# A change to a kernel

A Trainium2 kernel in Tile. Each change is traced through the code before it is run; then its result is given, and at the end why.

## The inputs

From the reference program:

~~~python
D_MODEL = 1024
BATCH = 1
SEQ = 512
DEPTH = 2
D_NSA = 512
D_LRU = 512
D_CONV = 512
D_MIX = D_NSA + D_LRU + D_CONV
HEAD_DIM = 64
N_HEADS = D_NSA // HEAD_DIM
N_KV = 2
N_REP = N_HEADS // N_KV
KV_W = N_KV * HEAD_DIM
L_CMP = 32
S_CMP = 16
CMP_HIDDEN = 256
L_SLC = 64
K_SEL = 16
WINDOW = 512
Q_BLOCK = 128
N_BRANCH = 3
ROPE_THETA = 10000.0
LRU_BLOCKS = 8
LRU_BLOCK_W = D_LRU // LRU_BLOCKS
LRU_CONV = 4
LRU_C = 8.0
CONV_K = 31
EPS = 1e-6
NEG = -1e30
FORCE = 1e4
COL_SIZES = (D_NSA, KV_W, KV_W, KV_W, KV_W, KV_W, KV_W, N_HEADS * N_BRANCH,
             D_NSA, D_LRU, D_LRU, D_CONV, D_CONV, D_CONV)
N_IN = D_NSA * 2 + KV_W * 6 + N_HEADS * N_BRANCH + D_LRU * 2 + D_CONV * 3
kernel_name = "hybrid_nsa_rglru_conformer_parallel"
_drawn_inputs = setup_inputs
def setup_inputs(seed: int = 0) -> dict:
    key = jax.random.key(seed)
    ks = jax.random.split(key, 24)
    f32 = jnp.float32
    nrm = lambda k, shape, s: jax.random.normal(k, shape, f32) * s
    u = jax.random.uniform(ks[13], (DEPTH, D_LRU), f32, 0.9, 0.999)
    sg = u ** (1.0 / LRU_C)
    lam = jnp.log(sg / (1.0 - sg))
    return {
        "x": jax.random.normal(ks[0], (BATCH, SEQ, D_MODEL), f32),
        "positions": jnp.broadcast_to(jnp.arange(SEQ, dtype=jnp.int32), (BATCH, SEQ)),
        "norm_g": 1.0 + nrm(ks[1], (DEPTH, D_MODEL), 0.02),
        "w_in": nrm(ks[2], (DEPTH, D_MODEL, N_IN), D_MODEL ** -0.5),
        "b_gate": nrm(ks[3], (DEPTH, N_HEADS * N_BRANCH), 0.02),
        "cmp_pos": nrm(ks[4], (DEPTH, 2, L_CMP, HEAD_DIM), 0.02),
        "cmp_w1": nrm(ks[5], (DEPTH, 2, L_CMP * HEAD_DIM, CMP_HIDDEN), (L_CMP * HEAD_DIM) ** -0.5),
        "cmp_w2": nrm(ks[6], (DEPTH, 2, CMP_HIDDEN, HEAD_DIM), CMP_HIDDEN ** -0.5),
        "lru_conv_w": nrm(ks[7], (DEPTH, LRU_CONV, D_LRU), LRU_CONV ** -0.5),
        "lru_conv_b": nrm(ks[8], (DEPTH, D_LRU), 0.02),
        "lru_w_a": nrm(ks[9], (DEPTH, LRU_BLOCKS, LRU_BLOCK_W, LRU_BLOCK_W), LRU_BLOCK_W ** -0.5),
        "lru_b_a": nrm(ks[10], (DEPTH, D_LRU), 0.02),
        "lru_w_i": nrm(ks[11], (DEPTH, LRU_BLOCKS, LRU_BLOCK_W, LRU_BLOCK_W), LRU_BLOCK_W ** -0.5),
        "lru_b_i": nrm(ks[12], (DEPTH, D_LRU), 0.02),
        "lru_lam": lam,
        "conv_dw_w": nrm(ks[14], (DEPTH, CONV_K, D_CONV), CONV_K ** -0.5),
        "conv_dw_b": nrm(ks[15], (DEPTH, D_CONV), 0.02),
        "conv_ln_g": 1.0 + nrm(ks[16], (DEPTH, D_CONV), 0.02),
        "conv_ln_b": nrm(ks[17], (DEPTH, D_CONV), 0.02),
        "conv_w_pw2": nrm(ks[18], (DEPTH, D_CONV, D_CONV), D_CONV ** -0.5),
        "w_out": nrm(ks[19], (DEPTH, D_MIX, D_MODEL), D_MIX ** -0.5),
        "final_g": 1.0 + nrm(ks[20], (D_MODEL,), 0.02),
    }
def setup_inputs(seed=0):
    import zlib
    import numpy as np
    out = dict(_drawn_inputs(seed))
    spreads = {}
    factors = {'norm_g': 4.4,
     'b_gate': 8.0,
     'cmp_pos': 8.0,
     'lru_b_a': 22.215,
     'lru_b_i': 8.0,
     'conv_dw_b': 4.775,
     'conv_ln_g': 8.0,
     'conv_ln_b': 8.0,
     'final_g': 8.762}
    for name, (base, spread) in spreads.items():
        noise = np.random.default_rng([zlib.crc32(name.encode()), seed]).standard_normal(out[name].shape)
        drawn = base * np.exp(spread * noise) if base else spread * noise
        out[name] = __import__('jax').numpy.asarray(drawn.astype(out[name].dtype))
    for name, factor in factors.items():
        out[name] = (out[name] * factor).astype(out[name].dtype)
    return out
~~~

## The kernel

This version passes the check below. Parts that the changes do not touch are left out, as marked.

~~~python
from contextlib import ExitStack
from types import SimpleNamespace
import concourse.bass as bass
import concourse.tile as tile
from concourse import mybir
from concourse._compat import with_exitstack
F32 = mybir.dt.float32
F32R = mybir.dt.float32r
BF16 = mybir.dt.bfloat16
I32 = mybir.dt.int32
AF = mybir.ActivationFunctionType
OP = mybir.AluOpType
AX = mybir.AxisListType
T = 512
DM = 1024
DEPTH = 2
NIN = 4376
EPS = 1e-6
BIG = 1e30
COL = dict(q=0, k_c=512, v_c=640, k_s=768, v_s=896, k_w=1024, v_w=1152, z_nsa=1304, u_lru=1816, z_lru=2328,
           glu_a=2840, glu_b=3352, z_conv=3864)
TWO_PI = 6.283185307179586
def split_two_pi():
    import numpy as np
    parts, rest = [], TWO_PI
    for _ in range(3):
        m = np.float32(rest)
        bits = np.array([m], np.float32).view(np.uint32) & np.uint32(0xFFFFF000)
        p = float(bits.view(np.float32)[0])
        parts.append(p)
        rest -= p
    return parts
LAST_ROWS = "s10 c s00 r30 s01 r20 d r10 t00 o0 t01 s11 v00 v01 r21 L N2 t10 W t11 r31 N3 o1 v10 v11 T2 r11 N1 r01 " \
            "T3 r00 N0 V2 T1 V3 T0 V1 V0"
START = "q3 c3 e3 p30 p31 q2 c2 w0 e2 t30 p20 t31 q1 p21 c1 w1 e1 t20 p10 t21 q0 p11 c0 w2 e0 t10 p00 t11 p01 t00 t01"
@with_exitstack
def tile_hybrid_trunk(ctx, tc, x_in, positions, norm_g, w_in, b_gate, cmp_pos, cmp_w1, cmp_w2, lru_conv_w,
                      lru_conv_b, lru_w_a, lru_b_a, lru_w_i, lru_b_i, lru_lam, conv_dw_w, conv_dw_b, conv_ln_g,
                      conv_ln_b, conv_w_pw2, w_out, final_g, inv_freq, out):
    nc = tc.nc
    ctx.enter_context(nc.allow_non_contiguous_dma(reason="small parameter vectors"))
    V, S, G, PE, SP = nc.vector, nc.scalar, nc.gpsimd, nc.tensor, nc.sync
    const = ctx.enter_context(tc.tile_pool(name="const", bufs=1))
    main = ctx.enter_context(tc.tile_pool(name="main", bufs=1))
    wpool = ctx.enter_context(tc.tile_pool(name="wpool", bufs=2))
    work = ctx.enter_context(tc.tile_pool(name="work", bufs=2))
    psum = ctx.enter_context(tc.tile_pool(name="psum", bufs=2, space=bass.MemoryType.PSUM))
    TAGS = dict(h=4, p=10, P=4, t=16)
    def big(name, dt=F32, tag="t"):
        return main.tile([128, 512], dt, name=name, tag=tag, bufs=TAGS[tag])
    def pair(name, dt=F32):
        return main.tile([128, 2, 512], dt, name=name, tag="p", bufs=TAGS["p"])
    def quad(name):
        return main.tile([128, 4, 512], F32R, name=name, tag="h", bufs=TAGS["h"])
    ident = const.tile([128, 128], F32, name="ident")
    identb = const.tile([128, 128], BF16, name="identb")
    zeros, one = (lambda z: (z[:, :192], z[0:1, 384:]))(big("zeros"))
    ones = const.tile([128, 1], F32, name="ones")
    mask = const.tile([128, 512], BF16, name="mask")
    maskb = mask[:, 384:]
    cmask = const.tile([128, 4, 32], BF16, name="cmask")
    seen = const.tile([128, 1], F32, name="seen")
# ... lines 63 to 65 left out
    power = const.tile([128, 1], F32, name="power")
# ... lines 67 to 76 left out
    fold = const.tile([124, 2, 32], F32, name="fold")
# ... lines 78 to 82 left out
    vcz = const.tile([128, 2, 2, 64], F32R, name="vcz")
    G.memset(vcz.bitcast(F32), 0.0)
    saved = [tc.dram_tile([128, 2, 512], F32, name=f"xs{t}") for t in range(4)]
    def load_x(l, X, order):
        for t in order:
            X[t] = pair(f"x{t}")
            SP.dma_start(out=X[t], in_=saved[t] if l else x_in[0, t * 128:(t + 1) * 128, :].rearrange(
                "p (a c) -> p a c", a=2))
        return X
    ctab = const.tile([128, 512], F32, name="ctab")
    stab = const.tile([128, 512], F32, name="stab")
    def rope_tables():
        c1, c2, c3 = split_two_pi()
        inv = const.tile([128, 2], F32, name="inv")
        SP.dma_start(out=inv, in_=inv_freq)
        pi = big("pi", I32)
        SP.dma_start(out=pi, in_=bass.AP(tensor=positions.tensor, offset=positions.offset, ap=[[0, 128], [1, 512]]))
        ang = big("ang")
        V.tensor_copy(ang, pi)
        V.tensor_scalar(ang, ang, inv[:, 0:1], None, op0=OP.mult)
        ki = big("ki", I32)
        V.tensor_scalar(ki, ang, 1.0 / TWO_PI, None, op0=OP.mult)
        kf = big("kf")
        V.tensor_copy(kf, ki)
        khi = big("khi", I32)
        V.tensor_scalar(khi, ki, 12, 12, op0=OP.arith_shift_right, op1=OP.arith_shift_left)
        kh = big("kh")
        V.tensor_copy(kh, khi)
        kl = big("kl")
        V.tensor_tensor(kl, kf, kh, op=OP.subtract)
        for c in (c1, c2, c3):
            for k in (kh, kl):
                V.scalar_tensor_tensor(ang, k, -c, ang, op0=OP.mult, op1=OP.add)
        V.tensor_scalar(ang, ang, 3.1415925, -3.1415925, op0=OP.min, op1=OP.max)
        S.activation(stab, ang, AF.Sin)
        V.tensor_scalar(stab, stab, inv[:, 1:2], None, op0=OP.mult)
        S.activation(ctab, ang, AF.Sin, scale=0.5)
        V.tensor_tensor(ctab, ctab, ctab, op=OP.mult)
        V.tensor_scalar(ctab, ctab, -2.0, 1.0, op0=OP.mult, op1=OP.add)
    def cast(out, in_):
        S.copy(out, in_)
    def lower(out, in_, hi, eng=None):
        (eng or V).tensor_tensor(out, in_, hi.bitcast(F32), op=OP.subtract)
    def raw_tile():
        return wpool.tile([128, 2048], F32, name="raw", tag="raw", bufs=2)
    def w_cols(l, *cols, rows=(0, 8)):
        k0, nk = rows
        n = sum(c[1] for c in cols)
        r = raw_tile()[:, :nk * n].rearrange("p (k c) -> p k c", k=nk)
        o = 0
        for c, m in cols:
            SP.dma_start(out=r[:, :, o:o + m],
                         in_=w_in[l, k0 * 128:(k0 + nk) * 128, c:c + m].rearrange("(k p) c -> p k c", p=128))
            o += m
        return r
    def w_tiles(l, name):
        for a in range(2):
            r = w_cols(l, (COL[name] + a * 256, 256))
            for i in range(2):
                yield w_pair(r, i * 128)
    def w_split(src, into=None):
        if into:
            hi, lo = into
        else:
            hi = wpool.tile([128, 1024], F32R, name="whi", tag="whi", bufs=3)
            lo = wpool.tile([128, 1024], F32R, name="wlo", tag="wlo", bufs=3)
            hi, lo = (w.rearrange("p (k c) -> p k c", k=src.shape[1]) for w in (hi, lo))
        cast(hi, src)
        lower(lo, src, hi)
        return hi, lo
    def w_pair(r, c0):
        parts = w_split(r[:, :, c0:c0 + 128])
        return [[part[:, k, :] for k in range(8)] for part in parts]
    turn = [0]
    def acc(wide=False):
        turn[0] += 1
        if wide and turn[0] % 2:
            return psum.tile([128, 512], F32, name="acc", tag="ps", bufs=3)
        return psum.tile([128, 512], F32, name="acc", tag="acc", bufs=2)
    def proj(Hh, Hl, w):
        p = acc(True)
        hi, lo = w
        n = 0
        for k in range(8):
            for w, h in ((hi, Hh), (hi, Hl), (lo, Hh)):
                PE.matmul(p, w[k], h[k], start=n == 0, stop=n == 23)
                n += 1
        return p
    def root_seed(y, v4):
        s = work.tile([128, 2], F32, name="nw", tag="nw", bufs=4)
        G.tensor_tensor(y, v4, power, op=OP.pow)
        V.tensor_scalar(s[:, 0:1], v4, -1.0, None, op0=OP.mult)
        return s
    def root_step(y, s):
        V.scalar_tensor_tensor(s[:, 1:2], y, s[:, 0:1], y, op0=OP.mult, op1=OP.mult)
        V.scalar_tensor_tensor(y, s[:, 1:2], 3.0, y, op0=OP.add, op1=OP.mult)
    def rsqrt(y, v4):
        root_step(y, root_seed(y, v4))
    def rms_norm(x, gb, name, last=False):
        y = pair(name)
        ss = work.tile([128, 4], F32, name="ss", tag="ss", bufs=4)
# ... lines 184 to 196 left out
    def load_g(ap):
        g = pair("g")
        SP.dma_start(out=g, in_=bass.AP(tensor=ap.tensor, offset=ap.offset, ap=[[0, 128], [512, 2], [1, 512]]))
        return g
    def opening(l, X):
# ... lines 202 to 204 left out
        WV, wv, hs, ss, sd = [None] * 8, [], {}, {}, {}
        def load_wv(*rows):
            wv.append(w_cols(l, (COL["v_s"], 128), (COL["v_w"], 152), rows=rows))
        def load_bg():
            o.bg = work.tile([128, 24], F32, name="bg", tag="bg", bufs=1)
            SP.dma_start(out=o.bg, in_=bass.AP(tensor=b_gate.tensor, offset=b_gate[l].offset, ap=[[0, 128], [1, 24]]))
        def loads():
            load_wv(0, 6)
            load_wv(6, 2)
            o.gb = load_g(norm_g[l])
            load_bg()
        def turned(t, n):
            p = psum.tile([128, 4, 128], F32, name="pt", tag="tr", bufs=2)
            for k in range(4):
                PE.transpose(p[:, k, :], hs[t][:, n, k * 128:(k + 1) * 128], ident)
            sl = slice(t * 128, (t + 1) * 128)
            o.last = [S.copy(H2[0][n][:, :, sl], p),
                      V.tensor_tensor(H2[1][n][:, :, sl], p, H2[0][n][:, :, sl].bitcast(F32), op=OP.subtract)]
        def value_weights(j):
            n = 3 if j < 2 else 2
            src = wv[j][:, :n] if len(wv) == 3 else wv[j // 2][:, 3 * j % 6:3 * j % 6 + n, :]
            hi, lo = (main.tile([128, 4 if j == 2 else 2, 512], F32R, name="wv",
                                tag=(f"kh{j}", f"kl{j}")[w] if j < 2 else f"qs{w}", bufs=1) for w in range(2))
            hi, lo = (w.rearrange("p a b -> p (a b)")[:, :n * 280].rearrange("p (k c) -> p k c", k=n) for w in (hi, lo))
            cast(hi, src)
            lower(lo, src, hi)
            WV[3 * j:3 * j + n] = [(hi[:, k], lo[:, k]) for k in range(n)]
        def norm(t):
            SP.dma_start(out=saved[t], in_=X[t])
            hs[t] = rms_norm(X[t], o.gb, "hnat", t == 0)
        def values(t):
            p = acc()
            sl = slice(t * 128, (t + 1) * 128)
            m = 0
            for k in range(8):
                for w, h in ((WV[k][0], o.Hh), (WV[k][0], o.Hl), (WV[k][1], o.Hh)):
                    PE.matmul(p[:, 0:280], h[k][:, sl], w, start=m == 0, stop=m == 23)
                    m += 1
            v = main.tile([128, 4, 2, 64], F32R, name="vv", tag="vv", bufs=4)
            pv = p[:, 0:256].rearrange("p (b d) -> p b d", b=4)
            S.copy(v[:, :, 0, :], pv)
            V.tensor_tensor(v[:, :, 1, :], pv, v[:, :, 0, :].bitcast(F32), op=OP.subtract)
            o.VV[t] = v
            gt = main.tile([128, 24], F32, name="gt", tag="gt", bufs=4)
            V.tensor_tensor(gt, p[:, 256:280], o.bg, op=OP.add)
            S.activation(gt, gt, AF.Tanh, scale=0.5)
            V.tensor_scalar(gt, gt, 0.5, 0.5, op0=OP.mult, op1=OP.add)
            o.GT[t] = gt
        def turned_tile(t):
            for n in range(2):
                turned(t, n)
        def weights():
            for j in range(3):
                value_weights(j)
# ... lines 259 to 270 left out
        gp = [psum.tile([128, 512], F32, name="acc", tag="ps", bufs=3) for n in range(2)]
        for n in range(2):
            PE.matmul(gp[n], one, grow[:, n * 512:(n + 1) * 512], start=True, stop=True)
        def squares(t):
            hs[t] = pair("hnat")
            ss[t] = work.tile([128, 4], F32, name="ss", tag="ss", bufs=4)
            S.activation(hs[t], X[t], AF.Square, accum_out=ss[t][:, 0:1])
        def seed(t):
            V.tensor_scalar(ss[t][:, 3:4], ss[t][:, 0:1], 4.0 / DM, 4.0 * EPS, op0=OP.mult, op1=OP.add)
            sd[t] = root_seed(ss[t][:, 2:3], ss[t][:, 3:4])
        def product(t, n):
            V.scalar_tensor_tensor(hs[t][:, n], X[t][:, n], ss[t][:, 2:3], gp[n], op0=OP.mult, op1=OP.mult)
        steps = dict(q=squares, c=seed, e=lambda t: root_step(ss[t][:, 2:3], sd[t]), p=product, t=turned, w=value_weights)
        with tc.manual_schedule(engines={mybir.EngineType.Activation, mybir.EngineType.DVE}):
            for step in START.split():
                steps[step[0]](*map(int, step[1:]))
        for t in (3, 2, 1, 0):
            values(t)
        return o
    def layer(l, X, o):
        Hh, Hl, VV, GT = o.Hh, o.Hl, o.VV, o.GT
        def chan(name, src2d, n):
            t = main.tile([128, 4, n], F32, name=name, tag=name, bufs=1)
            nat = big("nat")
            SP.dma_start(out=nat[:n], in_=src2d)
            p = psum.tile([128, 4, 32], F32, name="pt", tag="tr", bufs=2)
            for ct in range(4):
                PE.transpose(p[:, ct, :n], nat[:n, ct * 128:(ct + 1) * 128], ident[:n, :n])
            V.tensor_copy(t, p[:, :, :n])
            return t
        dww = chan("dww", conv_dw_w[l], 31)
        V.tensor_scalar(dww, dww, 0.5, None, op0=OP.mult)
        prm = main.tile([128, 4, 16], F32, name="prm", tag="prm", bufs=1)
        nat = big("nat")
        for i, a in enumerate((conv_dw_b, conv_ln_g, conv_ln_b, lru_conv_b, lru_b_a, lru_b_i, lru_lam)):
            SP.dma_start(out=nat[i:i + 1], in_=a[l:l + 1, :])
        SP.dma_start(out=nat[7:11], in_=lru_conv_w[l])
        pp = psum.tile([128, 4, 32], F32, name="pt", tag="tr", bufs=2)
        for ct in range(4):
            PE.transpose(pp[:, ct, :11], nat[:11, ct * 128:(ct + 1) * 128], ident[:11, :11])
        V.tensor_copy(prm[:, :, :11], pp[:, :, :11])
        DWB, LNG, LNB, LCB, LBA, LBI, LAM, LCW, CA, CN, HBA, HBI = 0, 1, 2, 3, 4, 5, 6, 7, 11, 12, 13, 14
        sp = work.tile([128, 4, 6], F32, name="sp", tag="sp", bufs=1)
        lam = prm[:, :, LAM]
        V.tensor_scalar(sp[:, :, 0], lam, -1.0, None, op0=OP.mult)
        V.tensor_tensor(sp[:, :, 1], lam, sp[:, :, 0], op=OP.min)
        S.activation(sp[:, :, 1], sp[:, :, 1], AF.Exp)
        V.tensor_scalar(sp[:, :, 2], sp[:, :, 1], 2.0, None, op0=OP.add)
        V.reciprocal(sp[:, :, 2], sp[:, :, 2])
        V.tensor_tensor(sp[:, :, 1], sp[:, :, 1], sp[:, :, 2], op=OP.mult)
        V.tensor_tensor(sp[:, :, 2], sp[:, :, 1], sp[:, :, 1], op=OP.mult)
        V.tensor_scalar(sp[:, :, 3], sp[:, :, 2], 1.0 / 17, None, op0=OP.mult)
        for c in (15, 13, 11, 9, 7, 5, 3):
            V.scalar_tensor_tensor(sp[:, :, 3], sp[:, :, 3], 1.0 / c, sp[:, :, 2], op0=OP.add, op1=OP.mult)
        V.scalar_tensor_tensor(sp[:, :, 3], sp[:, :, 3], 1.0, sp[:, :, 1], op0=OP.add, op1=OP.mult)
        V.tensor_scalar(sp[:, :, 4], sp[:, :, 0], 0.0, None, op0=OP.max)
        V.scalar_tensor_tensor(sp[:, :, 5], sp[:, :, 3], 2.0, sp[:, :, 4], op0=OP.mult, op1=OP.add)
        V.tensor_scalar(prm[:, :, CA], sp[:, :, 5], -4.0, None, op0=OP.mult)
        V.tensor_scalar(prm[:, :, CN], sp[:, :, 5], 4.0, None, op0=OP.mult)
        SG, CONV, KV, KH, KL, XC, R, IG, HL, QS, ZN, ML32, ZC, NT, SW, ML, MC = ([] for _ in range(17))
        MN = {}
        wab = []
        def conv_taps(ct, taps):
            u, a = CONV[ct]
            for j in taps:
                s = 30 - j
                V.scalar_tensor_tensor(a[:, s:], u[:, :T - s], dww[:, ct, j:j + 1], a[:, s:], op0=OP.mult, op1=OP.add)
        def halves(p, u, us, scale):
            S.activation(u, p, AF.Copy, scale=scale)
            for b in range(4):
                c = b ^ 1
                S.copy(us[b * 32:b * 32 + 32], u[c * 32:c * 32 + 32])
            V.tensor_tensor(u, u, ctab, op=OP.mult)
        def rope_pair(r, scale):
            u, us = pair("ru"), pair("rs")
            for i in range(2):
                halves(proj(Hh, Hl, w_pair(r, i * 128)), u[:, i], us[:, i], scale)
            V.tensor_tensor(us, us, stab.unsqueeze(1).to_broadcast([128, 2, 512]), op=OP.mult)
            V.tensor_tensor(u, u, us, op=OP.add)
            return u, us
        def split_pair(u, us):
            cast(us.bitcast(F32R), u)
            V.tensor_tensor(u.bitcast(F32R), u, us, op=OP.subtract)
            return us, u
        def out_weights(kt0, n, pairs=False):
            r = raw_tile().rearrange("p (k c) -> p k c", k=4)
            SP.dma_start(out=r, in_=w_out[l, kt0 * 128:(kt0 + 4) * 128, n * 512:(n + 1) * 512]
                         .rearrange("(k p) c -> p k c", p=128))
            W = []
            for k in (0, 2):
                hi, lo = w_split(r[:, k:k + 2], [pair("ow", F32R) for _ in range(2)] if pairs and k else None)
                W += [(hi[:, i], lo[:, i]) for i in range(2)]
            return W
        def out_rows(X, t, n, W, M):
            p = acc()
            mh, ml = M
            m = 0
            for k in range(4):
                for w, h in ((W[k][0], mh), (W[k][0], ml), (W[k][1], mh)):
                    PE.matmul(p, h[:, k], w, start=m == 0, stop=m == 11)
                    m += 1
            V.tensor_tensor(X[t][:, n], X[t][:, n], p, op=OP.add)
        def out_proj(X, kt0, M):
            for n in range(2):
                W = out_weights(kt0, n)
                for t in (3, 2, 1, 0):
                    out_rows(X, t, n, W, [m[:, :, t * 128:(t + 1) * 128] for m in M])
        KC = main.tile([128, 2, 2, 32], F32R, name="kc", tag="kc", bufs=1)
        KCH, KCL = KC[:, 0], KC[:, 1]
        def do_glu():
            wb, wa = w_tiles(l, "glu_b"), w_tiles(l, "glu_a")
            for c0 in range(0, 4, 2):
                for ct in (c0, c0 + 1):
                    p = proj(Hh, Hl, next(wb))
                    sg = big(f"sg{ct}")
                    S.activation(sg, p, AF.Tanh, scale=0.5)
                    SG.append(sg)
                for ct in (c0, c0 + 1):
                    p = proj(Hh, Hl, next(wa))
                    u = SG[ct]
                    V.scalar_tensor_tensor(u, u, 1.0, p, op0=OP.add, op1=OP.mult)
                    a = big(f"cv{ct}")
                    S.activation(a, u, AF.Identity, scale=dww[:, ct, 30:31], bias=prm[:, ct, DWB:DWB + 1])
                    CONV.append((u, a))
        KR, QR = [], []
        def do_k():
            KR.append(rope_pair(w_cols(l, (COL["k_s"], 128), (COL["k_w"], 128)), 1.0))
        def do_ks():
            hi, lo = split_pair(*KR[0])
            KH[:] = [main.tile([128, 2, 512], F32R, name=f"KH{g}", tag=f"kh{g}", bufs=1) for g in range(2)]
            KL[:] = [main.tile([128, 2, 512], F32R, name=f"KL{g}", tag=f"kl{g}", bufs=1) for g in range(2)]
            for g in range(2):
                for o in range(2):
                    SP.dma_start(out=KH[g][o * 64:o * 64 + 64].bitcast(F32), in_=hi[g * 64:g * 64 + 64])
                    SP.dma_start(out=KL[g][o * 64:o * 64 + 64].bitcast(F32), in_=lo[g * 64:g * 64 + 64])
        def do_kv():
            r = w_cols(l, (COL["k_c"], 256))
            for c in range(2):
# ... lines 409 to 411 left out
                if c == 0:
# ... lines 413 to 415 left out
                    V.tensor_tensor(dv, *(x.rearrange("p (m s) -> p m s", s=2) for x in (u, us)), op=OP.add)
                else:
                    S.copy(dv, p.rearrange("p (m s) -> p m s", s=2))
                KV.append(d)
        def do_lru_w():
            wab[:] = [big(f"wab{i}").rearrange("p (c j) -> p c j", c=4) for i in range(2)]
            for i, w in enumerate((lru_w_a, lru_w_i)):
                G.memset(wab[i], 0.0)
                for s in range(2):
                    SP.dma_start(out=wab[i][s * 64:s * 64 + 64, :, s * 64:s * 64 + 64],
                                 in_=w[l].rearrange("(c s) i j -> s i c j", s=2)[s])
        def u_lru(ct, w):
            p = proj(Hh, Hl, w)
            u = big("lu")
            S.copy(u, p)
            xc = big(f"xc{ct}")
            S.activation(xc, p, AF.Identity, scale=prm[:, ct, LCW + 3:LCW + 4], bias=prm[:, ct, LCB:LCB + 1])
            for j in range(3):
                s = 3 - j
                V.scalar_tensor_tensor(xc[:, s:], u[:, :T - s], prm[:, ct, LCW + j:LCW + j + 1], xc[:, s:],
                                       op0=OP.mult, op1=OP.add)
            XC.append(xc)
        def do_q():
            QS[:] = [main.tile([128, 4, 512], F32R, name=f"QS{o}", tag=f"qs{o}", bufs=1) for o in range(2)]
            for a in range(2):
                QR.append(rope_pair(w_cols(l, (COL["q"] + a * 256, 256)), -0.125))
        def do_qs(a):
            hi, lo = split_pair(*QR[a])
            for o in range(2):
                for part, half in ((hi, o), (lo, 1 - o)):
                    SP.dma_start(out=QS[o][half * 64:half * 64 + 64, a * 2:a * 2 + 2].bitcast(F32),
                                 in_=part[o * 64:o * 64 + 64])
        RP, GP = [], []
        def gate(ct):
            if ct == 0:
                V.tensor_scalar(prm[:, :, HBA:HBA + 2], prm[:, :, LBA:LBA + 2], 0.5, None, op0=OP.mult)
            if ct % 2 == 0:
                RP.append(pair("rr"))
                GP.append(pair("rg"))
            r, ig = RP[-1][:, ct % 2], GP[-1][:, ct % 2]
            p = acc()
            PE.matmul(p, wab[0][:, ct, :], XC[ct], start=True, stop=True)
            S.activation(r, p, AF.Tanh, scale=0.5, bias=prm[:, ct, HBA:HBA + 1])
            p = acc()
            PE.matmul(p, wab[1][:, ct, :], XC[ct], start=True, stop=True)
            S.activation(ig, p, AF.Tanh, scale=0.5, bias=prm[:, ct, HBI:HBI + 1])
            V.scalar_tensor_tensor(ig, ig, 1.0, XC[ct], op0=OP.add, op1=OP.mult)
# ... lines 463 to 466 left out
            V.scalar_tensor_tensor(r, sq, 1.0, r, op0=OP.add, op1=OP.mult)
            R.append(r)
            IG.append(ig)
        def do_scan():
            for ct in range(4):
                V.scalar_tensor_tensor(IG[ct], IG[ct], 0.5, R[ct], op0=OP.mult, op1=OP.mult)
                V.tensor_tensor_scan(XC[ct], XC[ct], IG[ct], 0.0, op0=OP.mult, op1=OP.add)
                HL.append(XC[ct])
        def z_nsa():
            for ct, w in enumerate(w_tiles(l, "z_nsa")):
                p = proj(Hh, Hl, w)
                if ct % 2 == 0:
                    ZN.append(pair("zn"))
                z = ZN[-1][:, ct % 2]
                S.activation(z, p, AF.Tanh, scale=0.5)
                V.scalar_tensor_tensor(z, z, 1.0, p, op0=OP.add, op1=OP.mult)
                yield
        def do_u_lru():
            for ct, w in enumerate(w_tiles(l, "u_lru")):
                u_lru(ct, w)
                if ct >= 2:
                    gate(ct - 2)
            for ct in range(4 - 2, 4):
                gate(ct)
            with tc.manual_schedule(engines={mybir.EngineType.Activation}):
                for rp in RP:
                    S.activation(rp, rp, AF.Sqrt)
        def z_lru():
            for ct, w in enumerate(w_tiles(l, "z_lru")):
                p = proj(Hh, Hl, w)
                z = big("z")
                S.activation(z, p, AF.Tanh, scale=0.5)
                V.scalar_tensor_tensor(z, z, 1.0, p, op0=OP.add, op1=OP.mult)
                V.scalar_tensor_tensor(HL[ct], z, 0.5, HL[ct], op0=OP.mult, op1=OP.mult)
                ML32.append(HL[ct])
                yield
        def do_z_conv():
            for ct, w in enumerate(w_tiles(l, "z_conv")):
                p = proj(Hh, Hl, w)
                z = big("zc")
                S.activation(z, p, AF.Tanh, scale=0.5)
                V.scalar_tensor_tensor(z, z, 1.0, p, op0=OP.add, op1=OP.mult)
                ZC.append(z)
        CMP = {}
        def do_prep(c):
            pos = work.tile([16, 128], F32, name="pos", tag="oe", bufs=1)
            SP.dma_start(out=pos, in_=cmp_pos[l, c].rearrange("(j s) d -> j (s d)", s=2))
            pt = psum.tile([128, 16], F32, name="pt", tag="tr", bufs=2)
            PE.transpose(pt, pos, ident[:16, :16])
            posT = work.tile([128, 16], F32, name="posT", tag="posT", bufs=1)
# ... lines 517 to 522 left out
            for hf in range(2):
# ... lines 524 to 528 left out
                M = pair("cMs", F32R).rearrange("p a b -> p (a b)")[:, :992].rearrange("p (j n) -> p j n", j=8)
# ... lines 530 to 532 left out
        def do_main(c, between):
# ... lines 534 to 536 left out
            ph = psum.tile([128, 256], F32, name="pt", tag="tr", bufs=2)
            for hf in range(2):
# ... lines 539 to 542 left out
                M = CMP[c, hf]
                for a in range(2):
                    hi, lo = w_split(r[:, 4 * a:4 * a + 4, :])
                    for k in range(4):
                        j = 4 * a + k
                        for w in (hi, lo):
                            PE.matmul(ph[:124], M[:, j], w[:, k], start=hf == 0 and j == 0 and w is hi,
                                      stop=hf == 1 and j == 7 and w is lo)
            hs = big("hs")[:124, :256]
            S.copy(hs, ph[:124])
            ph = psum.tile([128, 2, 64], F32, name="pt", tag="tr", bufs=2)
            for a in range(2):
                PE.matmul(ph[:, a], hs[:, a * 128:a * 128 + 128], fold.rearrange("p g n -> p (g n)"), start=True,
                          stop=True)
            hid = work.tile([128, 2, 64], F32, name="hid", tag="m")
            S.activation(hid, ph, AF.Tanh, scale=0.5)
            V.scalar_tensor_tensor(hid, hid, 1.0, ph, op0=OP.add, op1=OP.mult)
            if c == 0:
                pk = psum.tile([128, 2, 32], F32, name="pt", tag="tr", bufs=2)
                for a in range(2):
                    PE.matmul(pk.rearrange("p g n -> p (g n)"), w2[:, a].rearrange("p o d -> p (o d)"), hid[:, a, :],
                              start=a == 0, stop=a == 1)
                S.activation(KCH, pk, AF.Copy, scale=0.5)
                V.scalar_tensor_tensor(KCL, pk, 0.5, KCH.bitcast(F32), op0=OP.mult, op1=OP.subtract)
            else:
                pk = psum.tile([64, 64], F32, name="pt", tag="tr", bufs=2)
                for a in range(2):
                    PE.matmul(pk, hid[:, a, :], w2[:, a, 0, :], start=a == 0, stop=a == 1)
                for g in range(2):
                    b = slice(g * 32, g * 32 + 32)
# ... lines 573 to 576 left out
        def do_conv():
            for ct in range(4):
                conv_taps(ct, range(30))
        def do_ml():
            ML[:] = [quad("mlh"), quad("mll")]
            for ct in range(4):
                cast(ML[0][:, ct], ML32[ct])
                lower(ML[1][:, ct], ML32[ct], ML[0][:, ct])
        def do_ln():
            for t in range(4):
                p = psum.tile([128, 512], F32, name="pt", tag="tr", bufs=2)
                for ct in range(4):
                    PE.transpose(p[:, ct * 128:(ct + 1) * 128], CONV[ct][1][:, t * 128:(t + 1) * 128], ident)
                st = work.tile([128, 6], F32, name="st", tag="st")
                mv = work.tile([128, 4], F32, name="mv", tag="mv")
                V.bn_stats(st, p)
                V.bn_aggr(mv[:, 0:2], st)
                V.tensor_scalar(mv[:, 1:2], mv[:, 1:2], 4.0, 4.0 * EPS, op0=OP.mult, op1=OP.add)
                rsqrt(mv[:, 2:3], mv[:, 1:2])
                nt = big("nt")
                V.scalar_tensor_tensor(mv[:, 3:4], mv[:, 0:1], -1.0, mv[:, 2:3], op0=OP.mult, op1=OP.mult)
                S.activation(nt, p, AF.Identity, scale=mv[:, 2:3], bias=mv[:, 3:4])
                NT.append(nt)
            SWP = [[pair(f"sw{w}", F32R) for _ in range(2)] for w in range(2)]
            SW[:] = [[SWP[w][ct // 2][:, ct % 2] for w in range(2)] for ct in range(4)]
            for ct in range(4):
                p = psum.tile([128, 512], F32, name="pt", tag="tr", bufs=2)
                for t in range(4):
                    PE.transpose(p[:, t * 128:(t + 1) * 128], NT[t][:, ct * 128:(ct + 1) * 128], ident)
                y = big("y")
                s = big("s")
                S.activation(y, p, AF.Identity, scale=prm[:, ct, LNG:LNG + 1], bias=prm[:, ct, LNB:LNB + 1])
                S.activation(s, y, AF.Tanh, scale=0.5)
                V.scalar_tensor_tensor(s, s, 1.0, y, op0=OP.add, op1=OP.mult)
                cast(SW[ct][0], s)
                lower(SW[ct][1], s, SW[ct][0])
        def do_pw2():
            MC[:] = [quad("mch"), quad("mcl")]
            pw = None
            for ct in range(4):
                if ct % 2 == 0:
                    pw = [None] * 4
                    for a in range(2):
                        pwa = big("pwr").rearrange("p (k c) -> p k c", k=2)
                        SP.dma_start(out=pwa, in_=conv_w_pw2[l, a * 256:(a + 1) * 256, ct * 128:ct * 128 + 256]
                                     .rearrange("(k p) c -> p k c", p=128))
                        hi, lo = w_split(pwa, [big("pw", F32R).rearrange("p (k c) -> p k c", k=2) for _ in range(2)])
                        for k in range(2):
                            pw[a * 2 + k] = (hi[:, k], lo[:, k])
                p = acc()
                cs = slice((ct % 2) * 128, (ct % 2) * 128 + 128)
                m = 0
                for k in range(4):
                    for w, h in ((pw[k][0], SW[k][0]), (pw[k][0], SW[k][1]), (pw[k][1], SW[k][0])):
                        PE.matmul(p, w[:, cs], h, start=m == 0, stop=m == 11)
                        m += 1
                V.scalar_tensor_tensor(ZC[ct], ZC[ct], 0.25, p, op0=OP.mult, op1=OP.mult)
                cast(MC[0][:, ct], ZC[ct])
                lower(MC[1][:, ct], ZC[ct], MC[0][:, ct])
        def do_attn():
            GA = [GT[i].rearrange("p (h b) -> p h b", b=3) for i in range(4)]
            def compressed_weights(i):
                gates = GA[i]
                qs = slice(i * 128, (i + 1) * 128)
                pc = psum.tile([128, 4, 2, 2, 32], F32, name="pt", tag="tr", bufs=2)
                for h in range(8):
                    r, g = h % 4, h // 4
                    PE.matmul(pc[:, r, g], QS[h % 2][:, h // 2, qs], KC[:, :, g, :], start=h == 0, stop=False)
                pc = pc.rearrange("p r g w n -> p (r g) w n")
                PE.matmul(pc[:, :, 0, :], identb, cmask[:, i, :].unsqueeze(1).to_broadcast([128, 8, 32]), start=False,
                          stop=True)
                cs = work.tile([128, 8, 32], F32, name="cs", tag="cp")
                S.copy(cs, pc[:, :, 1, :])
                V.tensor_tensor(cs, pc[:, :, 0, :], cs, op=OP.add)
                sm = work.tile([128, 3, 8], F32, name="sm", tag="sm", bufs=4)
                V.tensor_reduce(sm[:, 0, :], cs, axis=AX.X, op=OP.min)
                cp = work.tile([128, 8, 32], F32, name="cp", tag="cp")
                G.tensor_tensor(cs, cs, sm[:, 0, :].unsqueeze(2).to_broadcast([128, 8, 32]), op=OP.subtract)
                S.activation(cp, cs, AF.Exp, scale=-1.0)
                V.tensor_reduce(sm[:, 1, :], cp, axis=AX.X, op=OP.add)
                V.reciprocal(sm[:, 2, :], sm[:, 1, :])
                rg = sm[:, 2, :].rearrange("p (r g) -> p r g", g=2)
                V.tensor_tensor(rg, rg, gates[:, :, 0].rearrange("p (g r) -> p r g", g=2), op=OP.mult)
                if i == 0:
                    V.tensor_scalar(sm[:, 2, :], sm[:, 2, :], seen, None, op0=OP.mult)
                V.tensor_tensor(cp, cp, sm[:, 2, :].unsqueeze(2).to_broadcast([128, 8, 32]), op=OP.mult)
                return cp
            def turned_compressed(cp):
                pt = psum.tile([128, 2, 128], F32, name="pt", tag="tr", bufs=2)
                for a in range(2):
                    PE.transpose(pt[:, a, :], cp[:, 4 * a:4 * a + 4, :].rearrange("p h n -> p (h n)"), ident)
                CT = big("ct", F32R).rearrange("p (a s q) -> p a s q", a=2, s=2)
                ch = work.tile([128, 2, 128], F32R, name="ch", tag="m")
                dn, up = slice(0, 64), slice(64, 128)
                S.copy(CT[dn, :, 0], pt[dn])
                S.copy(ch[up], pt[up])
                S.copy(CT[dn, :, 1], pt[up])
                V.tensor_tensor(CT[up, :, 0], pt[dn], CT[dn, :, 0].bitcast(F32), op=OP.subtract)
                V.tensor_tensor(CT[up, :, 1], pt[up], ch[up].bitcast(F32), op=OP.subtract)
                return CT
            def weights_of(i, h0, nh, b):
                L, g = (i + 1) * 128, h0 // 4
                qs = slice(i * 128, (i + 1) * 128)
                ps = psum.tile([128, 512], F32, name="ps", tag="ps", bufs=3)
                sc = ps[:, :nh * L].rearrange("p (r k) -> p r k", r=nh)
                for r in range(nh):
                    q = QS[(h0 + r) % 2][:, (h0 + r) // 2, qs]
                    PE.matmul(sc[:, r, :], q, KH[g][:, b, :L], start=r == 0, stop=False)
                    PE.matmul(sc[:, r, :], q, KL[g][:, b, :L], start=False, stop=i > 0 and r == nh - 1)
                hm = work.tile([128, 3, 4], F32, name="hm", tag="hm", bufs=8)
                P = big("P", tag="P")
                if i == 0:
                    PE.matmul(sc, identb, maskb.unsqueeze(1).to_broadcast([128, nh, 128]), start=False, stop=True)
                    V.tensor_reduce(hm[:, 0, :nh], sc, axis=AX.X, op=OP.min)
                for r in range(nh):
                    p = P[:, r * L:(r + 1) * L]
                    if i:
                        V.tensor_tensor_reduce(p, sc[:, r, :], mask[:, 512 - L:], 1.0, BIG, OP.add, OP.min,
                                               hm[:, 0, r:r + 1])
                    S.activation(p, p if i else sc[:, r, :], AF.Exp, scale=-1.0, bias=hm[:, 0, r:r + 1],
                                 accum_out=hm[:, 1, r:r + 1])
                V.reciprocal(hm[:, 2, :nh], hm[:, 1, :nh])
                for r in range(nh):
                    G.tensor_scalar(P[:, r * L:(r + 1) * L], P[:, r * L:(r + 1) * L], hm[:, 2, r:r + 1],
                                    GA[i][:, h0 + r, 1 + b:2 + b], op0=OP.mult, op1=OP.mult)
                return P
            def turned_weights(i, P, nh, dst):
                pt = psum.tile([128, 4, 128], F32, name="pt", tag="tr", bufs=2)
                for kb in range(nh * (i + 1)):
                    PE.transpose(pt[:, kb, :], P[:, kb * 128:(kb + 1) * 128], ident)
                src = pt[:, :nh * (i + 1), :].rearrange("p (r k) q -> p k r q", r=nh)
                S.copy(dst[0], src)
                V.tensor_tensor(dst[1], src, dst[0].bitcast(F32), op=OP.subtract)
            def new_po(g, CT):
                po = psum.tile([128, 512], F32, name="po", tag="po", bufs=1)
                PE.matmul(po, vcz[:, g].rearrange("p o d -> p (o d)"), CT.rearrange("p a s q -> p (a s q)"),
                          start=True, stop=False)
                return po
            def values(po, i, g, b, PT, last):
                for kb in range(i + 1):
                    v = VV[kb][:, 2 * b + g].rearrange("p o d -> p (o d)")
                    for w in range(2):
                        PE.matmul(po, v, PT[w][:, kb].rearrange("p r q -> p (r q)"), start=False,
                                  stop=last and kb == i and w == 1)
            def merged(po, i, g):
                qs = slice(i * 128, (i + 1) * 128)
                po4 = po.rearrange("p (a s q) -> p a s q", a=2, s=2)
                oe = work.tile([128, 2, 128], F32, name="oe", tag="oe", bufs=1)
                m = work.tile([128, 2, 128], F32, name="m", tag="m")
                for s in range(2):
                    mine, other = (slice(x * 64, x * 64 + 64) for x in (s, 1 - s))
                    S.copy(oe[mine], po4[other, :, s, :])
                    V.tensor_tensor(m[mine], po4[mine, :, s, :], oe[mine], op=OP.add)
                V.scalar_tensor_tensor(m, m, 0.5, ZN[g][:, :, qs], op0=OP.mult, op1=OP.mult)
                mh, ml = [w[:, 2 * g:2 * g + 2, :] for w in MN[i]]
                S.copy(mh, m)
                V.tensor_tensor(ml, m, mh.bitcast(F32), op=OP.subtract)
            for i in range(4):
                MN[i] = [None, None]
            def new_mn(i):
                MN[i][:] = [big(f"mn{w}", F32R).rearrange("p (k q) -> p k q", k=4) for w in range(2)]
            for i in (2, 3, 1):
                CT = turned_compressed(compressed_weights(i))
                new_mn(i)
                nh = {1: 2, 2: 1, 3: 1}[i]
                for g in range(2):
                    po = new_po(g, CT)
                    for v0 in range(0, 4, 2):
                        for b in range(2):
                            PT = [pair("pt", F32R).rearrange("p a (k r q) -> p (a k) r q", k=2, r=2) for _ in range(2)]
                            for r0 in range(0, 2, nh):
                                P = weights_of(i, 4 * g + v0 + r0, nh, b)
                                turned_weights(i, P, nh, [PT[w][:, :i + 1, r0:r0 + nh, :] for w in range(2)])
                            values(po[:, v0 * 128:(v0 + 2) * 128], i, g, b, PT, v0 == 2 and b == 1)
                    merged(po, i, g)
            def last_rows(X):
                new_mn(0)
                nxt = opening(l + 1, X) if l + 1 < DEPTH else None
                with tc.manual_schedule(engines={mybir.EngineType.PE}):
                    W, PTS, Ps, PO = {}, {}, {}, {}
                    def soft(g, b):
                        Ps[g, b] = weights_of(0, 4 * g, 4, b)
                    def turn(g, b):
                        PTS[g, b] = [big("pt", F32R).rearrange("p (k r q) -> p k r q", k=1, r=4) for _ in range(2)]
                        turned_weights(0, Ps[g, b], 4, PTS[g, b])
                    def comp():
                        PO["c"] = compressed_weights(0)
                    def turn_comp():
                        PO["c"] = turned_compressed(PO["c"])
                    def open_po(g):
                        PO[g] = new_po(g, PO["c"])
                    def vals(g, b):
                        values(PO[g], 0, g, b, PTS[g, b], b == 1)
                        if b == 1:
                            merged(PO[g], 0, g)
                    def rows(t, n):
                        if n not in W:
                            W[n] = out_weights(0, n, n == 1)
                        out_rows(X, t, n, W[n], MN[t])
                    steps = dict(s=soft, t=turn, c=comp, d=turn_comp, o=open_po, v=vals, r=rows)
                    if nxt:
                        steps |= nxt.steps
                    for step in LAST_ROWS.split():
                        if step[0] in steps:
                            steps[step[0]](*map(int, step[1:]))
                return nxt
            return last_rows
        if l == 0:
            rope_tables()
        do_glu()
        do_q()
        do_kv()
        do_lru_w()
        do_qs(0)
        do_k()
        do_qs(1)
        do_prep(0)
        do_ks()
        do_u_lru()
        do_prep(1)
        do_main(0, z_nsa())
        do_scan()
        do_main(1, z_lru())
        do_ml()
        do_conv()
        X = load_x(l, [None] * 4, range(4))
        do_z_conv()
        do_ln()
        out_proj(X, 4, ML)
        do_pw2()
        last_rows = do_attn()
        out_proj(X, 8, MC)
        return X, last_rows(X)
    X = [None] * 4
    o = opening(0, X)
    for l in range(DEPTH):
        X, o = layer(l, X, o)
    gb = load_g(final_g)
    for t in (2, 3, 1, 0):
        o = rms_norm(X[t], gb, "o", t == 0)
        for c in ((0, 1), (1, 2)) if t == 0 else ((0, 2),):
            SP.dma_start(out=out[0, t * 128:(t + 1) * 128, c[0] * 512:c[1] * 512].rearrange("p (a c) -> p a c", c=512),
                         in_=o[:, c[0]:c[1]])
_INS = ["x", "positions", "norm_g", "w_in", "b_gate", "cmp_pos", "cmp_w1", "cmp_w2", "lru_conv_w", "lru_conv_b",
        "lru_w_a", "lru_b_a", "lru_w_i", "lru_b_i", "lru_lam", "conv_dw_w", "conv_dw_b", "conv_ln_g", "conv_ln_b",
        "conv_w_pw2", "w_out", "final_g"]
def kernel(**inputs):
    import numpy as np
    import concourse.bacc as bacc
    from concourse.bass_utils import run_bass_kernel_spmd
    nc = bacc.Bacc("TRN2", target_bir_lowering=False, num_devices=1)
    arrays, args = {}, []
    for name in _INS:
        a = np.ascontiguousarray(inputs[name])
        arrays[f"in_{name}_dram"] = a
        args.append(nc.dram_tensor(f"in_{name}_dram", a.shape, mybir.dt.from_np(a.dtype), kind="ExternalInput").ap())
    freq = (10000.0 ** (-np.arange(0, 64, 2, dtype=np.float64) / 64)).astype(np.float32)
    sign = np.repeat(np.array([-1, 1, -1, 1], np.float32), 32)
    arrays["inv_freq_dram"] = np.stack([np.tile(freq, 4), sign], axis=1).copy()
    args.append(nc.dram_tensor("inv_freq_dram", (128, 2), F32, kind="ExternalInput").ap())
    args.append(nc.dram_tensor("out_0_dram", (1, T, DM), F32, kind="ExternalOutput").ap())
    with tile.TileContext(nc) as tc:
        tile_hybrid_trunk(tc, *args)
    r = run_bass_kernel_spmd(nc, [arrays], core_ids=[0])
    return r.results[0]["out_0_dram"]
~~~

## The check

Each version is built for the chip and then run in the instruction-level simulator with its race detector on. The run must end, and the outputs must be finite and agree with the reference within bounds. A version can fail by a data race, a semaphore race, a deadlock, NaN or inf, wrong values, a read of memory that it has not written, or a refusal by the build. The simulator fills memory that was never written with NaN and refuses most reads of bytes that still belong to an earlier tile. Tile gives a tile its slot at its first write; tiles of one tag take their slots in the order in which the code first writes them, while other ready work may be reordered; a deadlock over slots is found when the kernel is built.

## Change 1, to the kernel above

~~~diff
--- before.py
+++ after.py
@@ -1,4 +1,5 @@
 from contextlib import ExitStack
+from itertools import chain
 from types import SimpleNamespace
 import concourse.bass as bass
 import concourse.tile as tile
@@ -30,8 +31,10 @@
         parts.append(p)
         rest -= p
     return parts
-LAST_ROWS = "s10 c s00 r30 s01 r20 d r10 t00 o0 t01 s11 v00 v01 r21 L N2 t10 W t11 r31 N3 o1 v10 v11 T2 r11 N1 r01 " \
-            "T3 r00 N0 V2 T1 V3 T0 V1 V0"
+ROWS = "r20 r30 r21 L N2 W r31 N3 r10"
+AHEAD = 3
+FILL = {2: 2.5, 3: 2.5, 1: 5, 0: 9}
+LAST = "T2 r11 N1 v T3 r01 r00 N0 V2 T1 V3 T0 V1 V0"
 START = "q3 c3 e3 p30 p31 q2 c2 w0 e2 t30 p20 t31 q1 p21 c1 w1 e1 t20 p10 t21 q0 p11 c0 w2 e0 t10 p00 t11 p01 t00 t01"
 @with_exitstack
 def tile_hybrid_trunk(ctx, tc, x_in, positions, norm_g, w_in, b_gate, cmp_pos, cmp_w1, cmp_w2, lru_conv_w,
@@ -369,12 +372,15 @@
                 for w, h in ((W[k][0], mh), (W[k][0], ml), (W[k][1], mh)):
                     PE.matmul(p, h[:, k], w, start=m == 0, stop=m == 11)
                     m += 1
+                    if m < 12:
+                        yield
             V.tensor_tensor(X[t][:, n], X[t][:, n], p, op=OP.add)
+            yield
         def out_proj(X, kt0, M):
             for n in range(2):
                 W = out_weights(kt0, n)
                 for t in (3, 2, 1, 0):
-                    out_rows(X, t, n, W, [m[:, :, t * 128:(t + 1) * 128] for m in M])
+                    yield from out_rows(X, t, n, W, [m[:, :, t * 128:(t + 1) * 128] for m in M])
         KC = main.tile([128, 2, 2, 32], F32R, name="kc", tag="kc", bufs=1)
         KCH, KCL = KC[:, 0], KC[:, 1]
         def do_glu():
@@ -633,7 +639,8 @@
                 V.scalar_tensor_tensor(ZC[ct], ZC[ct], 0.25, p, op0=OP.mult, op1=OP.mult)
                 cast(MC[0][:, ct], ZC[ct])
                 lower(MC[1][:, ct], ZC[ct], MC[0][:, ct])
-        def do_attn():
+                yield
+        def do_attn(X):
             GA = [GT[i].rearrange("p (h b) -> p h b", b=3) for i in range(4)]
             def compressed_weights(i):
                 gates = GA[i]
@@ -735,52 +742,77 @@
                 MN[i] = [None, None]
             def new_mn(i):
                 MN[i][:] = [big(f"mn{w}", F32R).rearrange("p (k q) -> p k q", k=4) for w in range(2)]
-            for i in (2, 3, 1):
-                CT = turned_compressed(compressed_weights(i))
-                new_mn(i)
-                nh = {1: 2, 2: 1, 3: 1}[i]
-                for g in range(2):
-                    po = new_po(g, CT)
-                    for v0 in range(0, 4, 2):
-                        for b in range(2):
-                            PT = [pair("pt", F32R).rearrange("p a (k r q) -> p (a k) r q", k=2, r=2) for _ in range(2)]
-                            for r0 in range(0, 2, nh):
-                                P = weights_of(i, 4 * g + v0 + r0, nh, b)
-                                turned_weights(i, P, nh, [PT[w][:, :i + 1, r0:r0 + nh, :] for w in range(2)])
-                            values(po[:, v0 * 128:(v0 + 2) * 128], i, g, b, PT, v0 == 2 and b == 1)
-                    merged(po, i, g)
-            def last_rows(X):
-                new_mn(0)
+            nh = {0: 4, 1: 2, 2: 1, 3: 1}
+            Ps, PTS, CP, CT, PO, W, waiting = {}, {}, {}, {}, {}, {}, []
+            def soft(i, g, v0, b, r0):
+                Ps[i, g, v0, b, r0] = weights_of(i, 4 * g + v0 + r0, nh[i], b)
+            def turn(i, g, v0, b, r0):
+                if r0 == 0:
+                    if i == 0:
+                        PTS[i, g, v0, b] = [big("pt", F32R).rearrange("p (k r q) -> p k r q", k=1, r=4)
+                                            for _ in range(2)]
+                    else:
+                        PTS[i, g, v0, b] = [pair("pt", F32R).rearrange("p a (k r q) -> p (a k) r q", k=2, r=2)
+                                            for _ in range(2)]
+                    waiting.append((i, g, v0, b))
+                PT = PTS[i, g, v0, b]
+                turned_weights(i, Ps[i, g, v0, b, r0], nh[i], [w[:, :i + 1, r0:r0 + nh[i], :] for w in PT])
+            def vals():
+                i, g, v0, b = waiting.pop(0)
+                n = max(nh[i], 2)
+                if v0 == b == 0:
+                    PO[g] = new_po(g, CT[i])
+                last = v0 + n == 4 and b == 1
+                values(PO[g][:, v0 * 128:(v0 + n) * 128], i, g, b, PTS[i, g, v0, b], last)
+                if last:
+                    merged(PO[g], i, g)
+            def rows(t, n):
+                if n not in W:
+                    W[n] = out_weights(0, n, n == 1)
+                return out_rows(X, t, n, W[n], MN[t])
+            def steps(work):
+                for step in work.split():
+                    if step == "v":
+                        vals()
+                    elif step[0] == "r":
+                        yield from rows(*map(int, step[1:]))
+                    elif nxt:
+                        nxt.steps[step[0]](*map(int, step[1:]))
+            U = [(i, g, v0, b, r0) for i in (2, 3, 1, 0) for g in range(2) for v0 in range(0, 4, max(nh[i], 2))
+                 for b in range(2) for r0 in range(0, max(nh[i], 2), nh[i])]
+            begin = {i: [u[0] for u in U].index(i) for i in range(4)}
+            with tc.manual_schedule(engines={mybir.EngineType.PE}):
+                pw2 = do_pw2()
+                CP[2] = compressed_weights(2)
+                for k in range(AHEAD):
+                    soft(*U[k])
+                    next(pw2)
+                CT[2] = turned_compressed(CP[2])
+                for _ in pw2:
+                    pass
+                new_mn(2)
                 nxt = opening(l + 1, X) if l + 1 < DEPTH else None
-                with tc.manual_schedule(engines={mybir.EngineType.PE}):
-                    W, PTS, Ps, PO = {}, {}, {}, {}
-                    def soft(g, b):
-                        Ps[g, b] = weights_of(0, 4 * g, 4, b)
-                    def turn(g, b):
-                        PTS[g, b] = [big("pt", F32R).rearrange("p (k r q) -> p k r q", k=1, r=4) for _ in range(2)]
-                        turned_weights(0, Ps[g, b], 4, PTS[g, b])
-                    def comp():
-                        PO["c"] = compressed_weights(0)
-                    def turn_comp():
-                        PO["c"] = turned_compressed(PO["c"])
-                    def open_po(g):
-                        PO[g] = new_po(g, PO["c"])
-                    def vals(g, b):
-                        values(PO[g], 0, g, b, PTS[g, b], b == 1)
-                        if b == 1:
-                            merged(PO[g], 0, g)
-                    def rows(t, n):
-                        if n not in W:
-                            W[n] = out_weights(0, n, n == 1)
-                        out_rows(X, t, n, W[n], MN[t])
-                    steps = dict(s=soft, t=turn, c=comp, d=turn_comp, o=open_po, v=vals, r=rows)
-                    if nxt:
-                        steps |= nxt.steps
-                    for step in LAST_ROWS.split():
-                        if step[0] in steps:
-                            steps[step[0]](*map(int, step[1:]))
-                return nxt
-            return last_rows
+                filling = chain(out_proj(X, 8, MC), steps(ROWS))
+                due = 0
+                for k, u in enumerate(U):
+                    if k + AHEAD < len(U):
+                        soft(*U[k + AHEAD])
+                    for i in (3, 1, 0):
+                        if k == begin[i] - 6:
+                            CP[i] = compressed_weights(i)
+                        if k == begin[i] - 3:
+                            CT[i] = turned_compressed(CP[i])
+                            new_mn(i)
+                    turn(*u)
+                    due += FILL[u[0]]
+                    while due >= 1:
+                        next(filling, None)
+                        due -= 1
+                    if u[4] + nh[u[0]] >= 2 and len(waiting) > 1:
+                        vals()
+                for _ in chain(filling, steps(LAST)):
+                    pass
+            return nxt
         if l == 0:
             rope_tables()
         do_glu()
@@ -802,11 +834,9 @@
         X = load_x(l, [None] * 4, range(4))
         do_z_conv()
         do_ln()
-        out_proj(X, 4, ML)
-        do_pw2()
-        last_rows = do_attn()
-        out_proj(X, 8, MC)
-        return X, last_rows(X)
+        for _ in out_proj(X, 4, ML):
+            pass
+        return X, do_attn(X)
     X = [None] * 4
     o = opening(0, X)
     for l in range(DEPTH):
~~~

### Trace

1. Hunks in order.
   - An import of `chain`.
   - `LAST_ROWS` becomes `ROWS`, `AHEAD = 3`, `FILL` and `LAST`.
   - `out_rows` and `out_proj` become generators (tag `acc`, tiles `X`), and `do_pw2` yields once per `ct`.
   - `do_attn(X)` becomes one software pipeline over units `U`, with PE in a manual schedule. It touches tags `P`, `p`, `t`, `cp`, `ps`, `tr`, `po`, `acc`, `whi`, `wlo`, `raw`, `h` and the `kh/kl/qs` tags.
   - The layer tail drains `out_proj(X, 4, ML)` and returns `do_attn(X)`.
   - Pools and sizes are unchanged.

2. Are any generators left unrun? `for _ in out_proj(X, 4, ML): pass` drains the first. `next(pw2)` runs three times, then `for _ in pw2` drains it. `out_proj(X, 8, MC)` and `steps(ROWS)` are drained by `chain(filling, steps(LAST))`. `MC[:]` is filled at the first `next(pw2)`, before `out_proj` slices `MC`. No block is lost.

3. The unit list. i=2 gives 2·2·2·2 = 16 units (k 0..15), i=3 gives 16 (16..31), i=1 gives 8 (32..39) and i=0 gives 4 (40..43). So `begin` is 0, 16, 32, 40. CP[3] is made at k=10 and CT[3] at 13; CP[1] at 26, CT[1] at 29; CP[0] at 34, CT[0] at 37. Each CT is defined before its `new_po`, and only one returned `cp` is alive at a time, so two `cp` slots hold a `cs` and its `cp`.

4. Fill arithmetic. One `out_rows` yields 11 + 1 = 12 times. The MC projection is 8·12 = 96, and ROWS has five row blocks, 60 more: 156. `FILL` gives 40 + 40 + 40 + 36 = 156. Cumulative `due` is 80 after k=31, 100 after k=35, 120 after 39, 129 after 40, 138 after 41, 147 after 42 and 156 after 43.

5. Can `W` overwrite K or Q still needed? `value_weights` takes tags `kh0/kl0/kh1/kl1/qs0/qs1`, one slot each. `L N2 W` is reached at the 133rd `next`, inside k=41. The last `soft(*U[43])` is issued at k=40, and the last `compressed_weights` at k=34. Every reader of `QS`, `KH` and `KL` therefore precedes `W` in code, and the slots come free without any later PE instruction.

6. Do rows read finished `MN`? `vals` lags one group. The last group of i=3 is popped at k=32, and that of i=1 at k=40. r20 starts at next 97 (k=35), when MN[2] is long done. r30 starts at 109 (k=37), after MN[3]. r10 starts at 145 (k=42), after MN[1] merged at k=40. MN[0] waits for `v` in LAST; r01 and r00 follow it. All reads come after their writers.

7. Do the norms see whole X? N2 follows r20 and r21; N3 follows r30 and r31; N1 follows r10 and r11; N0 follows r01 and r00. The MC projection ends at next 96, before any of them. Correct.

8. Tag `P`, 4 slots: at trip k, `soft(k+3)` makes units k..k+3 live. Unit k-1 was transposed by `turn` in the previous trip, earlier on PE. Four fit. The three `ps` banks are freed by VectorE's `tensor_tensor_reduce`, for i=0 by the ScalarE exps, and both need only a `P` slot. `hm` has 8 slots for four live tiles.

9. Tag `p`, 10 slots. At pw2: X 4, ZN 2, SW 4 = 10, and soft takes no pair. The first PT comes after pw2 is drained, so SW's slots return. In steady state X 4 + ZN 2 + two PT groups of 2 = 10. At k=40 r21 needs two `ow` pairs: X 4, ZN 2, PT of k=39 2, `ow` 2 = 10, since i=0's PT uses tag `t`. At k=41 PT 39 is gone; `g` and the first `hnat` bring 10 again.

10. N3 makes 10 again. It is traced at next 145, k=42, with X 3 (N2 is the last use of X[2]), ZN 2, `ow` 2, `g` and `hnat` 2. Does its write wait on something behind it? X[2] is released by N2, traced before N3; ZN[0] is released by `merged(PO[0], 0, 0)`, traced at the end of k=42 after N3. That merge needs PE values of U[41], PT tiles of tag `t`, `oe` and `m`; none is a `p` tile or a result of N3. r10's matmuls lie between on PE, and need W[0], MN[1] and `acc`, none from N3. ScalarE and VectorE are not in the manual schedule, so ready merge work may pass the waiting norm. The wait resolves. In LAST, T2 frees `hnat` 2 before N1, which comes before the last `v`: X 2, ZN[1], `ow` 2, `g`, `hnat` 3 and the new one make 8. The inside of `rms_norm` is partly left out; its visible pair is one.

11. Tag `t`, 16 slots. During pw2: ZC 4 and six tiles for each half, 16. CT[2] arrives after ct=2, when ct 0 and 1 have released the first half. Late, at most: MN 8, CT 1, i=0's PT 4 = 13. It fits. MN tiles take slots only at `merged`.

12. Tags `whi/wlo`, 3 each: W[0] takes two and W[1] one, because its k=2 part uses pairs. Each earlier projection's tiles are released by matmuls ahead on PE. `raw` has two: L needs both after the row weights have been cast, and W's casts release them. Tag `h`: MC and ML hold 4; T2 rewrites them in LAST, after both projections.

13. PSUM: 2 + 3 + 2 + 1 = 8 banks. `out_rows` now leaves an accumulation open in its `acc` bank while soft, turn and vals run. The Trainium skill's PSUM page says a first matmul clears bits over its own 2 KiB bank only. The interleaved groups use `ps`, `tr` and `po` banks, and the filler keeps a single `acc` group open, so no partial sum is lost. `compressed_weights` and `weights_of` keep their own start flags.

14. The `po` bank, one slot: `new_po` is called when v0 = b = 0, after the previous group's `merged`, since `waiting` is FIFO. For n = 2 the slices are 0:256 and 256:512, and for i=0 it is 0:512; `last` holds at v0+n = 4 and b = 1. PT shapes match: pair viewed as 4×2×128, big as 1×4×128. After k=43 one group remains, popped by the single `v`.

15. Layer 1: `nxt` is None, so upper-case steps are skipped, and `v` is tested first in lower case. In layer 0, V2..V0 write new `vv` and `gt` after the last `v` has read the old ones. `opening` is called earlier than before, and part of its body is left out; its printed loads run only at L.

16. Weighing: every count fits, and the readers precede the reusers. The riskiest place is the tenth `p` tile at N3, closed by N2's last use of X[2], which depends on nothing from N3. Next is W over the K/Q tags, closed by `if k + AHEAD < len(U)` ending soft at k=40. The forecast is a pass, with slot deadlock as the remaining risk.

Verdict before the run: it passes the check (chance of passing: 82 in 100).

### Result

The version passed the check.

## Why change 1 passed

A near version deadlocked:

~~~text
DeadlockException: Deadlock detected!
Tile raw_4206 (needed by I-4207, InstDMACopy from kernel.py::137) is waiting for a slot of tag 'raw' (without tag= or offset=, a tile's tag is its name) of pool 'wpool' (bufs=2); all of that tag's slots are held by raw_3679, raw_4142.
Tile ow_3686 (needed by I-3688, InstTensorTensor from kernel.py::128) is waiting for a slot of tag 'p' of pool 'main' (bufs=10); all of that tag's slots are held by g_3675, ow_3685, pt_3619, pt_3620, x0_1864, x1_1866, x2_1868, x3_1870, zn_1354, zn_1445.
[cut]
~~~

From that version to this one:

~~~diff
--- before.py
+++ after.py
@@ -32,5 +32,5 @@
         rest -= p
     return parts
-ROWS = "r20 r30 L r21 N2 W r31 N3 r10"
+ROWS = "r20 r30 r21 L N2 W r31 N3 r10"
 AHEAD = 3
 FILL = {2: 2.5, 3: 2.5, 1: 5, 0: 9}
~~~

Tag `p` of `main` has ten slots, and the spot that the two versions fill differently is trip k=40. There next 121 starts r21, whose `out_weights(0, n, n == 1)` takes two `ow` pairs. Live then are four X, two ZN and the two PT pairs of U[39], so the `ow` pairs make ten. The fill loop runs before that trip's `vals()`, so the PT pairs are freed only by matmuls behind r21's first nine (nexts 121 to 129) in the manual PE order, and the ninth reads the second `ow` pair.

`ROWS = "r20 r30 r21 L N2 W r31 N3 r10"` keeps L, with its `g` pair, until next 133 in k=41. By then k=40's `vals()` has read U[39]'s PT, and `g` and the N2 `hnat` make ten again.

The near version runs L before r21. Its message shows `g_3675` and `ow_3685` beside two `pt`, four X and two `zn`; `ow_3686`, needed by an `InstTensorTensor` (likely `lower`), gets no slot. r21 cannot finish, the PT reads stand behind it, and `g` is freed only by later norms. The `raw` line likely follows: `raw_3679`, likely r21's weights, is still awaiting `lower`.

The rule comes from the check's statement and the message: slots go in order of first write, and when all of a tag's slots are held and every holder has a reader that stands behind the waiter, a cycle closes. The chip: not run.

The trace in hindsight. Step 9 decided it: at k=40 it counts X 4, ZN 2, PT 2 and `ow` 2 as ten, and puts `g` at k=41, after PT 39 is gone. That is the place where the near version broke. Step 16 ranked the tenth pair at N3 higher; that wait also resolves, since N2, traced before N3, is the last use of X[2]. Recounted and right: 96 + 60 = 156 yields, next 133 in k=41, next 145 in k=42, eight PSUM banks. Steps 10, 12 and 15 lean partly on left-out lines of `rms_norm` and `opening` (H2, the steps table). The pass settles the doubt about a slot deadlock at N3 and about the early call of `opening`, for the build and simulator only.

To carry over. When filler work is woven into a manually ordered PE stream, count each tag's live tiles at every filler step, with tiles whose last reader comes later on PE counted as held. Check where a long-lived load such as `g` takes its slot relative to the tiles the next matmuls need.
